# A change to a kernel

A Trainium2 kernel in Tile. Each change is traced through the code before it is run; then its result is given, and at the end why.

## The inputs

From the reference program:

~~~python
D_MODEL = 2048
BATCH = 1
SEQ = 256
DEPTH = 2
GRID_W = 64
N_MIXERS = 2
HEAD_DIM = 128
A_HEADS = 16
A_KV_HEADS = 4
ROPE_THETA = 10000.0
A_Q_BLOCK = 128
A_QKV_WIDTH = (A_HEADS + 2 * A_KV_HEADS) * HEAD_DIM
B_GROUPS = ((128, 1), (512, 4), (2048, 16))
B_HEADS_PER_GROUP = 8
B_Q_BLOCK = 64
B_WIDTH = len(B_GROUPS) * B_HEADS_PER_GROUP * HEAD_DIM
B_QKV_WIDTH = 3 * B_WIDTH
REL_BUCKETS = 32
REL_MAX_DISTANCE = 1024
D_FF = 5632
CONV_WIDTH = 3
EPS = 1e-6
NEG_INF = -1e30
N_A_LAYERS = (DEPTH + 1) // 2
N_B_LAYERS = DEPTH // 2
kernel_name = "hybrid_axial_gqa_dilated_convffn_encoder"
_drawn_inputs = setup_inputs
def setup_inputs(seed: int = 0) -> dict:
    key = jax.random.key(seed)
    ks = jax.random.split(key, 16)
    f32 = jnp.float32
    nrm = lambda k, shape, sc: jax.random.normal(k, shape, f32) * sc
    return {
        "x": jax.random.normal(ks[0], (BATCH, SEQ, D_MODEL), f32),
        "a_w_qkv": nrm(ks[1], (N_A_LAYERS, D_MODEL, A_QKV_WIDTH), D_MODEL ** -0.5),
        "a_w_o": nrm(ks[2], (N_A_LAYERS, A_HEADS * HEAD_DIM, D_MODEL), (A_HEADS * HEAD_DIM) ** -0.5),
        "a_q_gain": 1.0 + nrm(ks[3], (N_A_LAYERS, HEAD_DIM), 0.02),
        "a_k_gain": 1.0 + nrm(ks[4], (N_A_LAYERS, HEAD_DIM), 0.02),
        "b_w_qkv": nrm(ks[5], (N_B_LAYERS, D_MODEL, B_QKV_WIDTH), D_MODEL ** -0.5),
        "b_w_o": nrm(ks[6], (N_B_LAYERS, B_WIDTH, D_MODEL), B_WIDTH ** -0.5),
        "rel_bias": nrm(ks[7], (REL_BUCKETS, len(B_GROUPS) * B_HEADS_PER_GROUP), 0.5),
        "mix_norm": 1.0 + nrm(ks[8], (DEPTH, D_MODEL), 0.02),
        "ffn_norm": 1.0 + nrm(ks[9], (DEPTH, D_MODEL), 0.02),
        "w_up": nrm(ks[10], (DEPTH, D_MODEL, 2 * D_FF), D_MODEL ** -0.5),
        "conv_w": nrm(ks[11], (DEPTH, CONV_WIDTH, 2 * D_FF), CONV_WIDTH ** -0.5),
        "conv_b": nrm(ks[12], (DEPTH, 2 * D_FF), 0.01),
        "w_down": nrm(ks[13], (DEPTH, D_FF, D_MODEL), D_FF ** -0.5),
        "final_norm": 1.0 + nrm(ks[14], (D_MODEL,), 0.02),
    }
def setup_inputs(seed=0):
    import zlib
    import numpy as np
    out = dict(_drawn_inputs(seed))
    spreads = {}
    factors = {'a_q_gain': 8.0,
     'a_k_gain': 8.0,
     'mix_norm': 8.0,
     'conv_b': 5.507,
     'final_norm': 21.625,
     'ffn_norm': 4.929,
     'rel_bias': 3.565}
    for name, (base, spread) in spreads.items():
        noise = np.random.default_rng([zlib.crc32(name.encode()), seed]).standard_normal(out[name].shape)
        drawn = base * np.exp(spread * noise) if base else spread * noise
        out[name] = __import__('jax').numpy.asarray(drawn.astype(out[name].dtype))
    for name, factor in factors.items():
        out[name] = (out[name] * factor).astype(out[name].dtype)
    return out
~~~

## The kernel

This version passes the check below. Parts that the changes do not touch are left out, as marked.

~~~python
from contextlib import ExitStack
import concourse.bass as bass
import concourse.tile as tile
from concourse import mybir
from concourse._compat import with_exitstack
F32 = mybir.dt.float32
F32R = mybir.dt.float32r
AF = mybir.ActivationFunctionType
ALU = mybir.AluOpType
AX = mybir.AxisListType
P = 128
D = 2048
NT = 256
NKT = D // P
# ... lines 15 to 19 left out
NRAW, NHL = 4, 4
AHEAD = 60
# ... lines 22 to 25 left out
def tile_encoder(ctx: ExitStack, tc: tile.TileContext, x, xT, w_a, w_ao, q_gain, k_gain, w_b, w_bo,
                 rel_bias, gains, w_up, conv, w_down, final_norm, rope, ident_c, onehot, out):
    nc = tc.nc
    PS = bass.MemoryType.PSUM
    cpool = ctx.enter_context(tc.tile_pool(name="cpool", bufs=1))
    hpool = ctx.enter_context(tc.tile_pool(name="hpool", bufs=1))
    spool = ctx.enter_context(tc.tile_pool(name="spool", bufs=1))
    small = ctx.enter_context(tc.tile_pool(name="small", bufs=2))
    accp = ctx.enter_context(tc.tile_pool(name="accp", bufs=4, space=PS))
    psp = ctx.enter_context(tc.tile_pool(name="psp", bufs=4, space=PS))
    dpool = ctx.enter_context(tc.tile_pool(name="dpool", bufs=1, space=bass.MemoryType.DRAM))
    ident = cpool.tile([P, P], F32, name="ident")
    gain = cpool.tile([P, 4, NKT], F32, name="gain")
# ... lines 39 to 46 stand in the diff
    h = hpool.tile([P, 2, D], F32, name="h")
    uid = [0]
    def nm(s):
        uid[0] += 1
        return f"{s}_{uid[0]}"
    def ps_tile():
        return psp.tile([P, 512], F32, tag="ps", name=nm("ps"))
    turn = [0]
    def copy(o, i):
        turn[0] ^= 1
        if turn[0]:
            nc.scalar.activation(o, i, AF.Copy)
        else:
            nc.vector.tensor_copy(o, i)
    pending, spare, beside = [], [], []
    def start(gen):
        if next(gen, StopIteration) is not StopIteration:
            pending.append(gen)
    def step(mid=False):
        if mid:
            beside[:] = [g for g in beside if next(g, StopIteration) is not StopIteration]
            return
        while pending:
            if next(pending[0], StopIteration) is not StopIteration:
                return
            pending.pop(0)
        if spare and next(spare[0], StopIteration) is StopIteration:
            spare.pop(0)
    def drain(keep=0):
        while len(pending) > keep or beside:
            step(True)
            if len(pending) > keep:
                step()
    def feed(accs, lhs, kg, wap, first, last, by_m=False, pieces=1, mid=None):
        raws, w = [], 2048 // pieces
        for i in range(max(pieces, 2)):
            if pieces < 4 or i % 2 == 0:
                raws.append(spool.tile([P, 2, 512], F32, tag="raw", name=nm("raw"), bufs=NRAW))
            w = min(w, 1024)
            r = raws[-1].rearrange("p a c -> p (a c)")
            k = i % 2 if pieces == 4 else 0
            nc.sync.dma_start(r[:, k * w:(k + 1) * w], wap[:, i * w:(i + 1) * w])
            if mid is not None:
                mid(i)
        def mms(order):
            for m, kt in order:
                (wh, wl), j = hls[kt // 2], kt % 2
                xh, xl = lhs[4 * kg + kt][:2]
                st, sp = first and kt == 0, last and kt == 3
                c = slice(m * P, (m + 1) * P)
                nc.tensor.matmul(accs[m], xh[:, c], wh[:, j, :], start=st, stop=False)
                nc.tensor.matmul(accs[m], xh[:, c], wl[:, j, :], start=False, stop=False)
                nc.tensor.matmul(accs[m], xl[:, c], wh[:, j, :], start=False, stop=sp)
        hls = []
        for s in range(2):
            wh = spool.tile([P, 2, 512], F32R, tag="wh", name=nm("wh"), bufs=NHL)
            wl = spool.tile([P, 2, 512], F32R, tag="wl", name=nm("wl"), bufs=NHL)
            r = raws[s]
            with tc.high_priority(offset=AHEAD):
                for i in range(max(pieces // 2, 1)):
                    c = slice(i, i + 1) if pieces == 4 else slice(0, 2)
                    nc.scalar.activation(wh[:, c], r[:, c], AF.Copy)
                    nc.vector.tensor_tensor(wl[:, c], r[:, c], wh[:, c].bitcast(F32), ALU.subtract)
            hls.append((wh, wl))
            if not by_m:
                for kt in (2 * s, 2 * s + 1):
                    mms([(m, kt) for m in range(2)])
                    step(kt % 2 == 0)
        if by_m:
            mms([(m, kt) for m in range(2) for kt in range(4)])
    def new_acc():
        return [accp.tile([P, 512], F32, tag="acc", name=nm("acc")) for _ in range(2)]
    def project(w, n, lhs, kgs, by_m=False):
        accs = new_acc()
        for i, kg in enumerate(kgs):
            end = i == len(kgs) - 1
            feed(accs, lhs, kg, w[n, kg], i == 0, end, by_m and end)
        return accs
    def project_last(w, n, lhs, kgs, first_done, last_done):
        accs = new_acc()
        for i, kg in enumerate(kgs[:-2]):
            feed(accs, lhs, kg, w[n, kg], i == 0, False)
        tail = []
        for kg in kgs[-2:]:
            hls = []
            for i in range(2):
                raw, wh, wl = (spool.tile([P, 2, 512], dt, tag=t, name=nm(t), bufs=b)
                               for t, dt, b in (("raw", F32, NRAW), ("wh", F32R, NHL), ("wl", F32R, NHL)))
                nc.sync.dma_start(raw.rearrange("p a c -> p (a c)"), w[n, kg][:, i * 1024:(i + 1) * 1024])
                with tc.high_priority(offset=AHEAD):
                    nc.scalar.activation(wh, raw, AF.Copy)
                    nc.vector.tensor_tensor(wl, raw, wh.bitcast(F32), ALU.subtract)
                hls.append((wh, wl))
            tail.append((kg, hls))
        def mms(o, m, cols, kg, hls, first, last):
            for kt in range(4):
                (wh, wl), j = hls[kt // 2], kt % 2
                xh, xl = lhs[4 * kg + kt][:2]
                c = slice(m * P, (m + 1) * P)
                nc.tensor.matmul(o, xh[:, c], wh[:, j, cols], start=first and kt == 0, stop=False)
                nc.tensor.matmul(o, xh[:, c], wl[:, j, cols], start=False, stop=False)
                nc.tensor.matmul(o, xl[:, c], wh[:, j, cols], start=False, stop=last and kt == 3)
        for i, (kg, hls) in enumerate(tail):
            mms(accs[0], 0, slice(0, 512), kg, hls, False, i == 1)
        first_done(accs[0])
        mms(accs[1], 1, slice(0, 512), *tail[0], False, True)
        parts = []
        for a in range(2):
            o = ps_tile()[:, :NT]
            mms(o, 1, slice(a * NT, (a + 1) * NT), *tail[1], True, True)
            parts.append(o)
        last_done(accs[1], parts)
    def project2(w, n0, n1, lhs, kgs, late, first_done, hook=None, cuts=()):
        a0, a1 = new_acc(), new_acc()
        cuts = (0, *cuts, len(kgs) - late, len(kgs))
        for c0, c1 in zip(cuts, cuts[1:]):
            part, end = range(c0, c1), c1 == len(kgs)
            if end:
                drain()
            for accs, n in ((a0, n0), (a1, n1)):
                for i in part:
                    kg = kgs[i]
                    mid = hook and hook(n == n0, kg)
                    feed(accs, lhs, kg, w[n, kg], i == 0, i == len(kgs) - 1,
                         pieces=4 if hook and i < 2 else 2 if hook else 1, mid=mid)
                if end and n == n0:
                    first_done(a0)
        return a1
    def split_in_order(hi, lo, src):
        tc.keep_in_program_order(nc.scalar.activation(hi, src, AF.Copy))
        tc.keep_in_program_order(nc.vector.tensor_tensor(lo, src, hi.bitcast(F32), ALU.subtract))
# ... lines 178 to 184 left out
        nc.scalar.activation(hi, src, AF.Copy, scale=sc)
# ... lines 186 to 188 left out
    def mm3(o, lhsT, rhs, ls, rs, start, stop):
        (lh, ll), (rh, rl) = lhsT, rhs
# ... lines 191 to 193 left out
        nc.tensor.matmul(o, lh[ls], rh[rs], start=start, stop=False)
        nc.tensor.matmul(o, lh[ls], rl[rs], start=False, stop=False)
        nc.tensor.matmul(o, ll[ls], rh[rs], start=False, stop=stop)
    def pair_tile(pool, shape, tag, bufs=1, whole=False):
        if whole:
            return pool.tile(shape, F32, tag=tag + "h", name=nm(tag), bufs=bufs), None
        return tuple(pool.tile(shape, F32R, tag=tag + c, name=nm(tag + c), bufs=bufs) for c in "hl")
    def new_hT(kt):
        t = hpool.tile([P, 2 * NT], F32R, tag=f"x{kt}", name=nm("xh"))
        return t[:, :NT], t[:, NT:], t
    def pair_slot(kt, shape, dt=F32, name="pr"):
        return hpool.tile(shape, dt, tag=f"a{kt // 2}", name=nm(name))
    def new_slots(kts):
        slots = {}
        for kt in kts[::2]:
            t = pair_slot(kt, [P, 4, NT], F32R, "a")
            for j in range(2):
                slots[kt + j] = t[:, 2 * j], t[:, 2 * j + 1]
        return slots
# ... lines 213 to 216 left out
    def quad_tile(pool, tag, bufs=1):
        return pool.tile([P, 4, 8, 32], F32, tag=tag, name=nm("quad"), bufs=bufs)
    def wide_tile(pool, tag, bufs=1):
        return pool.tile([P, 8, P], F32, tag=tag, name=nm("wide"), bufs=bufs)
    def quad_T(quad, at, src):
        nc.vector.transpose(quad[:, :, at, :], src.rearrange("p (x c t) -> p c x t", c=4, t=32))
    def quad_move(o, quad, qcs=QC):
        for q, c in qcs:
            nc.gpsimd.tensor_copy(o[32 * c:32 * c + 32, :, 32 * q:32 * q + 32],
                                  quad[32 * q:32 * q + 32, c])
    def block_T(o, s, b, g):
        rows, cols = slice(32 * g, 32 * g + 32), slice(32 * b, 32 * b + 32)
        nc.vector.transpose(o[cols].rearrange("p a (m t) -> p a m t", m=2)[:, :, :, rows],
                            s[rows].rearrange("p m (a c) -> p a m c", c=P)[:, :, :, cols])
    next_space = [None]
    def late_transpose(hT, n, g, pool, tag):
        def put(kt, src):
            hT[kt] = new_hT(kt)
# ... lines 235 to 241 stand in the diff
                    block_T(t, h[:, :, n * 512:(n + 1) * 512], b, gr)
            yield
            for j in range(4):
                put(4 * n + j, t[:, j, :])
            return
        space, quad_tag, wide_tag = next_space[0]
        src = h[:, :, n * 512:(n + 1) * 512]
        quad, o = quad_tile(space, *quad_tag), wide_tile(space, *wide_tag)
        for m in range(2):
            quad_T(quad, slice(m, 8, 2), src[:, m])
        quad_move(o, quad, BY_POOL)
        yield
        for q, c in BY_ACT:
            nc.scalar.activation(o[32 * c:32 * c + 32, :, 32 * q:32 * q + 32], quad[32 * q:32 * q + 32, c], AF.Copy)
        for q, c in BY_DVE:
            rows, cols = slice(32 * q, 32 * q + 32), slice(32 * c, 32 * c + 32)
            nc.vector.transpose(o[cols, :, rows].rearrange("p (j m) t -> p j m t", m=2),
                                src[rows].rearrange("p m (j c) -> p j m c", c=P)[:, :, :, cols])
        yield
        yield
        for j in range(4):
            if j % 2 == 0:
                yield
            put(4 * n + j, o[:, 2 * j:2 * j + 2].rearrange("p m c -> p (m c)"))
    def rsqrt_mean(dst, ss, n, eps=EPS):
        w = ss.shape[-1]
        ms = small.tile([P, w], F32, tag="ms", name=nm("ms"))
        nc.vector.tensor_scalar(ms, ss, 1.0 / n, eps, op0=ALU.mult, op1=ALU.add)
        nc.gpsimd.tensor_tensor(dst, ms, nhalf[:, :w], ALU.pow)
    warm = spool.tile([P, 2, 512], F32R, tag="wl", name="warm", bufs=NHL)
    nc.vector.memset(warm[:, 0, :].bitcast(F32), 0.0)
    wps = ps_tile()
    for _ in range(NWARM):
        nc.tensor.matmul(wps, warm[:, 0, :P], warm[:, 0, :], start=True, stop=True)
    def finish_rstd(ss):
        tot = small.tile([P, 2], F32, tag="tot", name=nm("tot"))
        nc.vector.tensor_reduce(tot, ss, axis=AX.X, op=ALU.add)
        rstd = small.tile([P, 2], F32, tag="rstd", name=nm("rstd"))
        rsqrt_mean(rstd, tot, D)
        return rstd
    def add_residual(accs, n):
        for m in range(2):
            hs = h[:, m, n * 512:(n + 1) * 512]
            nc.vector.tensor_tensor(hs, accs[m], hs, ALU.add)
# ... lines 286 to 289 left out
    def load_taps(l):
        cr = spool.tile([P, 3, P], F32, tag="cr", name=nm("cr"), bufs=1)
        cw = spool.tile([P, NROW], F32, tag="cw", name=nm("cw"), bufs=1)
# ... lines 293 to 295 left out
        def turn():
            yield
            t = ps_tile()
            for a in range(3):
                w = min(P, NROW - a * P)
                nc.tensor.transpose(t[:, a * P:a * P + w], cr[:w, a, :], ident[:w, :w])
            nc.vector.tensor_copy(cw, t[:, :NROW])
        return cw, turn()
    def evac_scaled(pool, accs, rstd, bufs=2):
        o = pool.tile([P, 2, 512], F32, tag="stg", name=nm("stg"), bufs=bufs)
        for m in range(2):
            nc.scalar.activation(o[:, m, :], accs[m], AF.Copy, scale=rstd[:, m:m + 1])
        return o
# ... lines 309 to 323 stand in the diff
            us = [fp.tile([P, 4, 2, 129], F32, name=nm("u")) for _ in range(3)]
            for u in us:
                nc.gpsimd.memset(u[:, :, 0, P:], 0.0)
            def halves(v):
                return v.rearrange("p (m t) -> p m t", m=2)
            def conv(blk):
                n, u, c = blk
# ... lines 331 to 336 left out
                for j in range(4):
                    cj = halves(c[:, j])
                    for i, o in ((0, 0), (2, 1)):
                        nc.vector.scalar_tensor_tensor(cj, halves(flat[:, j, o:o + NT])[:, ::-1], tap(n, j, i), cj,
                                                       ALU.mult, ALU.add)
                    if j == 1:
                        yield
            def turned(s, u):
                quad = quad_tile(fp, "quad", 2)
                for m in range(2):
                    quad_T(quad, slice(m, 8, 2), s[:, m])
                for q, c in QC:
                    nc.gpsimd.tensor_copy(u[32 * c:32 * c + 32, :, :, 32 * q:32 * q + 32],
                                          quad[32 * q:32 * q + 32, c].rearrange("p (j m) t -> p j m t", m=2))
            def gate_gen(accs, blk, value):
                s = evac_scaled(fp, accs, rstd, 1)
                yield
                if value is None:
# ... lines 355 to 357 left out
                with tc.issue_after(value[4].pop()):
                    turned(s, blk[1])
            def product(value):
                n, u, cv, cg, made, _, _ = value
                yield from conv((n, u, cv))
                made.append(nc.gpsimd.tensor_tensor(cv, cg, cv, ALU.mult).ins)
            def value_gen(accs, blk, gate, last):
                s = evac_scaled(fp, accs, rstd, 1)
                yield
                turned(s, blk[1])
                for _ in range(1 if last else 4):
                    yield
                yield from conv(gate)
                nc.scalar.activation(gate[2], gate[2], AF.Silu)
                if last is not None:
                    yield
                    yield from act_split(last)
# ... lines 375 to 386 stand in the diff
                yield
                yield
                yield from act_split(value)
            def next_u():
# ... lines 391 to 396 stand in the diff
                for p in range(p0, p1):
                    k0 = 4 * (p - p0)
                    slots.update(new_slots(range(k0, k0 + 4)))
                    cg = fp.tile([P, 4, NT], F32, tag="cg", name=nm("cg"))
                    cv = fp.tile([P, 4, NT], F32, tag="cv", name=nm("cv"))
                    gate, value = (p, next_u(), cg), (NPAIR + p, next_u(), cv, cg, [], slots, k0)
                    def gate_done(accs, gate=gate, last_value=last_value):
                        start(gate_gen(accs, gate, last_value))
                    if p == 0:
                        va = project2(w_up[l], 0, NPAIR, hT, kgs, 1, gate_done)
                    else:
                        gate_done(project(w_up[l], p, hT, kgs))
                        va = project(w_up[l], NPAIR + p, hT, kgs)
# ... lines 410 to 416 stand in the diff
                        for m in range(2):
                            cols = slice(n * 512, (n + 1) * 512)
# ... lines 419 to 425 stand in the diff
                        return
# ... lines 427 to 433 stand in the diff
                def root(sc, base):
                    ms = small.tile([P, 1], F32, tag="ms", name=nm("ms"))
                    nc.vector.tensor_scalar(ms, sc, 1.0 / D, base, op0=ALU.mult, op1=ALU.add)
                    r = small.tile([P, 1], F32, tag="rstd", name=nm("rstd"))
                    nc.gpsimd.tensor_tensor(r, ms, nhalf[:, :1], ALU.pow)
                    return r
                outv = out.rearrange("(p m) c -> m p c", m=2)
# ... lines 441 to 447 stand in the diff
                        nc.vector.tensor_scalar(hs, hs, r, None, op0=ALU.mult)
                def send(m, c0, c1, eng):
                    eng.dma_start(outv[m, :, c0:c1], h[:, m, c0:c1])
                def first_out(acc):
                    hs = h[:, 0, 1536:]
                    nc.vector.tensor_tensor(hs, acc, hs, ALU.add)
                    square_into(hs, ss[:, 0, 3:4])
                    r = root(ss[:, 0, 3:4], part[:, 0:1])
                    put(0, 1536, 2048, "fin", r)
# ... lines 457 to 459 left out
                    send(0, 1024, 2048, nc.sync)
                def last_out(acc, parts):
                    hs = h[:, 1, 1536:]
                    nc.vector.tensor_tensor(hs, acc, hs, ALU.add)
                    s2 = small.tile([P, 2], F32, tag="s2", name=nm("s2"), bufs=1)
                    ha, hb = hs[:, :NT], hs[:, NT:]
                    nc.vector.tensor_tensor(ha, parts[0], ha, ALU.add)
# ... lines 467 to 473 stand in the diff
                    put(1, 0, 512, "dve", r)
                    put(1, 512, 1024, "act", r)
                    send(1, 0, 512, nc.sync)
                    send(1, 512, 1024, nc.scalar)
                    put(1, 1024, 1536 + NT, "dve", r)
                    send(1, 1024, 1536, nc.sync)
                    put(1, 1536 + NT, 2048, "fin", r)
# ... lines 481 to 492 stand in the diff
        hTn, ss = {}, new_ss()
        def done(accs, n):
            add_residual(accs, n)
            sumsq_cols(ss, n, junk)
            start(late_transpose(hTn, n, g_next, pool, tag))
        done(project2(w, 0, 1, slots, kgs, late, lambda a: done(a, 0), None, cuts), 1)
        for n in (2, 3):
            done(project(w, n, slots, kgs), n)
        return hTn, ss
    def evac_split(pool, accs, rstd, whole=None):
        hi, lo = pair_tile(pool, [P, 2, 512], "v") if whole is None else (whole, None)
        for m in range(2):
            split_scaled(hi[:, m, :], lo if lo is None else lo[:, m, :], accs[m], rstd[:, m:m + 1])
        return hi, lo
    def heads_T(o, s):
        for hp in range(2):
            if hp:
                yield
            t = ps_tile()
            for j in range(2):
                for m in range(2):
                    i = 2 * hp + j
                    nc.tensor.transpose(t[:, j * NT + m * P:j * NT + (m + 1) * P],
                                        s[:, m, i * P:(i + 1) * P], ident)
            hi, lo = (v[:, 2 * hp:2 * hp + 2, :].rearrange("p a c -> p (a c)") for v in o)
            with tc.high_priority(offset=AHEAD):
                split(hi, lo, t)
    def heads_T_dve(o, s, pool, tag):
        hi, lo = o
        t = hi if lo is None else pool.tile([P, 4, NT], F32, tag=tag, name=nm("tT"))
# ... lines 523 to 527 left out
        if lo is not None:
            split(hi, lo, t)
    def mixer_a():
        with tc.tile_pool(name="apool", bufs=1) as ap:
# ... lines 532 to 538 left out
            def tables():
                nc.sync.dma_start(rp, rope)
                for i, (nme, g) in enumerate((("k", k_gain), ("q", q_gain))):
# ... lines 542 to 544 left out
                    st = ap.tile([P, 2, P], F32, name="st_" + nme)
# ... lines 546 to 553 left out
            def load_xT(n):
                xt = ap.tile([P, 4, NT], F32, tag=("qTh", "qTl", "vh", "vl")[n], name=nm("xt"))
                def load(j0, j1):
                    nc.sync.dma_start(xt[:, j0:j1, :], xT[:, 4 * n + j0:4 * n + j1, :])
                def prep(j):
                    kt = 4 * n + j
# ... lines 560 to 567 left out
                def mid(i):
# ... lines 569 to 590 left out
            def qk_post(accs, which, keep, scale=1.0, spread=False):
                s = evac_scaled(ap, accs, rstd[0], 1)
                ct, st = tabs[which]
# ... lines 594 to 596 left out
                t2 = ap.tile([P, 2, 512], F32, tag="t2", name=nm("t2"))
# ... lines 598 to 621 left out
            slots = {}
# ... lines 623 to 680 left out
            def times_v(g, i, pTs):
                at = 4 * g + i
                first = next(pTs)
# ... lines 684 to 696 left out
            def turn_pair(i, prs):
                quad = pair_slot(16 + i, [P, 4, 8, 32], name="quad")
# ... lines 699 to 702 left out
            def by_transfer(g, i, prs):
                quad = yield from turn_pair(i, prs)
# ... lines 705 to 710 left out
                o = pair_slot(20 + i, [P, 4, 8, 32], name="wide")
                for c in range(4):
                    nc.sync.dma_start(o[32 * c:32 * c + 32].rearrange("a q x t -> a q (x t)"),
                                      bass.AP(tensor=there.tensor, offset=there.offset + 256 * c,
                                              ap=[[1024, 32], [32768, 4], [1, 256]]))
                for _ in range(4 if g < 2 else 3):
                    yield
                def pTs():
                    for j in range(2):
                        pT = new_pT()
                        split_in_order(*(t.rearrange("p x (q t) -> p q x t", q=4) for t in pT),
# ... lines 722 to 724 left out
            def by_copies(g, i, prs):
                quad = yield from turn_pair(i, prs)
                o = pair_slot(20 + i, [P, 8, P], name="wide")
                quad_move(o, quad)
                for _ in range(3):
                    yield
                def pTs():
                    for j in range(2):
                        pT = new_pT()
                        split_in_order(*pT, o[:, 4 * j:4 * j + 4])
                        yield pT
                yield from times_v(g, i, pTs())
            def by_identity(g, i, prs):
                def pTs():
                    for j in range(2):
                        t = ps_tile().rearrange("p (x c) -> p x c", c=P)
                        for m in range(2):
                            for kt in range(2):
                                nc.tensor.transpose(t[:, 2 * m + kt, :], prs[j][:, m, kt * P:(kt + 1) * P], ident)
                        pT = new_pT()
                        split(*pT, t)
                        yield pT
                yield
                yield
                yield from times_v(g, i, pTs())
            for g in range(4):
# ... lines 751 to 779 stand in the diff
            next_space[0] = bp, ("stg", 2), ("vl", 1)
            drain(1)
            step()
            rstd = finish_rstd(ss_in)
            slots = {}
            kgs = list(range(4))
            btg = [bp.tile([P, 4, P], F32, name=f"btg{g}") for g in range(2)]
            def lines(first, start):
                return bass.AP(tensor=scr.tensor, offset=scr.offset + first * 1024 + start - (P - 1),
                               ap=[[1, P], [1024, 4], [1, P]])
            def biases(hf, g):
                if g == 0:
                    bt0 = bp.tile([P, 4, 2, NT], F32, tag="bt0", name=nm("bt0"))
                    for m in range(2):
                        for b in range(2):
                            rho, sig = divmod(255 + b - m, 2)
                            nc.gpsimd.dma_start(bt0[:, :, m, b * P:(b + 1) * P],
                                                lines(4 * hf, 1023 - sig * 256 - rho))
                    return [bt0[:, i].rearrange("p m (b c) -> p m b c", b=2)[:, :, :, ::-1] for i in range(4)]
                bt = btg[g - 1]
                nc.gpsimd.dma_start(bt, lines(8 * g + 4 * hf, 1023 - 256 * (g + 1) - 127))
# ... lines 801 to 803 left out
            for hf in range(2):
# ... lines 805 to 814 left out
                def s_gen(g, accs, kT, bts, nmx=nmx, lsum=lsum, nmv=nmv, probs=probs, e=e):
                    qs = evac_scaled(bp, accs, rstd)
                    qT = pair_tile(bp, [P, 4, NT], "qT", 1, g > 0)
# ... lines 818 to 861 left out
                def value_stage(hf=hf, probs=probs, e=e, vs=vs):
# ... lines 863 to 912 left out
                    for n in range(2):
                        quad = new_quad()
# ... lines 915 to 919 left out
                    for n in (2, 3):
                        i = 2 * (n - 2)
                        quad = new_quad()
# ... lines 923 to 968 left out
def _constants():
# ... lines 970 to 979 left out
    oh = np.zeros((P, 1024), np.float32)
# ... lines 981 to 988 left out
    return rope, np.eye(P, dtype=np.float32), oh
# ... lines 990 to 992 left out
def kernel(**inputs):
# ... lines 994 to 998 left out
    rope, eye, oh = _constants()
# ... lines 1000 to 1024 left out
    for name, v in ins:
        v = np.ascontiguousarray(v)
        arrays[f"in_{name}_dram"] = v
        args.append(nc.dram_tensor(f"in_{name}_dram", v.shape, mybir.dt.from_np(v.dtype), kind="ExternalInput").ap())
    args.append(nc.dram_tensor("out_0_dram", (NT, D), F32, kind="ExternalOutput").ap())
# ... lines 1030 to 1033 left out
~~~

## The check

Each version is built for the chip and then run in the instruction-level simulator with its race detector on. The run must end, and the outputs must be finite and agree with the reference within bounds. A version can fail by a data race, a semaphore race, a deadlock, NaN or inf, wrong values, a read of memory that it has not written, or a refusal by the build. The simulator fills memory that was never written with NaN and refuses most reads of bytes that still belong to an earlier tile. Tile gives a tile its slot at its first write; tiles of one tag take their slots in the order in which the code first writes them, while other ready work may be reordered; a deadlock over slots is found when the kernel is built.

## Change 1, to the kernel above

~~~diff
--- before.py
+++ after.py
@@ -39,8 +39,6 @@
     nhalf = cpool.tile([P, 8], F32, name="nhalf")
     act0 = cpool.tile([P, 8], F32, name="act0")
     nc.gpsimd.memset(nhalf, -0.5)
-    ones = cpool.tile([P, P], F32, name="ones")
-    nc.gpsimd.memset(ones, 1.0)
     nc.scalar.dma_start(gain, gains)
     nc.scalar.activation(act0, nhalf, AF.Copy)
     nc.gpsimd.dma_start(ident, ident_c)
@@ -235,7 +233,7 @@
             split_scaled(*hT[kt][:2], src, gain[:, g, kt:kt + 1])
         yield
         if n < 3:
-            t = pool.tile([P, 4, NT], F32, tag=tag, name=nm("tT"))
+            t = pool.tile([P, 4, NT], F32, tag=tag, name=nm("tT"), bufs=1)
             for b in range(4):
                 yield
                 for gr in range(4):
@@ -309,15 +307,19 @@
     def ffn(l, hT, ss_in, cw, g_next, last, side=None):
         with tc.tile_pool(name=nm("fpool"), bufs=1) as fp:
             junk = junk_of(fp)
-            next_space[0] = fp, ("quad", 2), ("tT", 1)
+            next_space[0] = fp, ("quad", 2), ("cv", 1)
             drain(1)
             step()
             rstd = finish_rstd(ss_in)
             part = small.tile([P, 2], F32, tag="part", name=nm("part"), bufs=1)
             hTn, ss = {}, new_ss()
-            if last:
-                fin = fp.tile([P, D], F32, name="fin")
-                nc.gpsimd.dma_start(fin, final_norm.partition_broadcast(P))
+            fins = []
+            def fin(c0, c1):
+                return fins[c0 // 512][:, c0 % 512:(c1 - 1) % 512 + 1]
+            def load_fin():
+                for n in range(4):
+                    fins.append(hpool.tile([P, 512], F32, tag=f"x{n}", name=nm("fin")))
+                    nc.gpsimd.dma_start(fins[n], final_norm[n * 512:(n + 1) * 512].partition_broadcast(P))
             def tap(n, j, i):
                 k = 16 * n + 4 * (0, 2, 1, 3)[i] + j
                 return cw[:, k:k + 1]
@@ -375,12 +377,102 @@
             def act_split(value):
                 slots, k0 = value[5:]
                 cv = value[2]
+                if k0 // 4 in fast:
+                    slots[-1 - k0 // 4] = combined(cv, k0)
+                    yield
+                    return
                 for j in range(4):
                     hi, lo = slots[k0 + j]
                     tc.keep_in_program_order(nc.scalar.activation(hi, cv[:, j, :], AF.Copy))
                     nc.vector.tensor_tensor(lo, cv[:, j, :], hi.bitcast(F32), ALU.subtract)
                     if j == 1:
                         yield
+            def combined(cv, k0):
+                v = cv.rearrange("p (b j) (m t) -> p b j m t", b=2, m=2)
+                st = fp.tile([P, 4, 2, P], F32, tag="sum", name=nm("st"), bufs=3)
+                a11, a21, a12, a22 = v[:, 0, :, 0], v[:, 0, :, 1], v[:, 1, :, 0], v[:, 1, :, 1]
+                for o, x, y in ((0, a21, a22), (2, a21, a11), (1, a11, st[:, 0]), (3, a12, st[:, 1])):
+                    nc.vector.tensor_tensor(st[:, o], x, y, ALU.subtract)
+                own = [pair_slot(k0 + 2 * i, [P, 4, 2, P], F32R, "s") for i in range(2)]
+                sx = fp.tile([P, 6, 2, P], F32R, tag="sx", name=nm("sx"), bufs=2)
+                hA, lA, hB, lB = sx[:, 0:2], sx[:, 2:4], sx[:, 4], sx[:, 5]
+                split_in_order(*own, st)
+                split_in_order(hA, lA, v[:, :, :, 0])
+                split_in_order(hB, lB, a22)
+                pick = {1: (hA[:, 0], lA[:, 0]), 2: (hA[:, 1], lA[:, 1]), 4: (hB, lB)}
+                for q, i in ((5, 0), (6, 1), (7, 2), (3, 3)):
+                    pick[q] = own[0][:, i], own[1][:, i]
+                return pick
+            def fast_unit(acc, pick, wap0, wap1, begun, first, end):
+                def load(wap, i):
+                    r = spool.tile([P, 2, 512], F32, tag="raw", name=nm("raw"), bufs=NRAW)
+                    nc.sync.dma_start(r.rearrange("p a c -> p (a c)"), wap[:, i * 1024:(i + 1) * 1024])
+                    return r
+                def new_sum():
+                    return fp.tile([P, 2, 512], F32, tag="sum", name=nm("sum"), bufs=3)
+                b11, b12, b22, b21 = load(wap0, 0), load(wap1, 0), load(wap1, 1), load(wap0, 1)
+                with tc.high_priority(offset=2 * AHEAD):
+                    t1 = new_sum()
+                    nc.gpsimd.tensor_tensor(t1, b11, b12, ALU.add)
+                    nc.vector.tensor_tensor(b12, b12, b22, ALU.add)
+                    t2 = new_sum()
+                    nc.vector.tensor_tensor(t2, b11, b12, ALU.add)
+                    t4 = new_sum()
+                    nc.gpsimd.tensor_tensor(t4, t2, b21, ALU.add)
+                for i, (q, r) in enumerate(((1, b11), (2, b21), (5, t1), (3, b22), (7, b12), (6, t2), (4, t4))):
+                    wh = spool.tile([P, 2, 512], F32R, tag="wh", name=nm("wh"), bufs=NHL)
+                    wl = spool.tile([P, 2, 512], F32R, tag="wl", name=nm("wl"), bufs=NHL)
+                    with tc.high_priority(offset=AHEAD):
+                        nc.scalar.activation(wh, r, AF.Copy)
+                        nc.vector.tensor_tensor(wl, r, wh.bitcast(F32), ALU.subtract)
+                    xh, xl = pick[q]
+                    for j in range(2):
+                        st = q not in begun and j == 0
+                        sp = q in end and j == 1
+                        nc.tensor.matmul(acc[q], xh[:, j], wh[:, j], start=st, stop=False)
+                        nc.tensor.matmul(acc[q], xh[:, j], wl[:, j], start=False, stop=False)
+                        nc.tensor.matmul(acc[q], xl[:, j], wh[:, j], start=False, stop=sp)
+                    begun.add(q)
+                    step(i % 2 == 0)
+            def fold(acc, n0, n1):
+                def hs(m, n):
+                    return h[:, m, n * 512:(n + 1) * 512]
+                tt, pool = nc.vector.tensor_tensor, nc.gpsimd.tensor_tensor
+                one, two = (fp.tile([P, 2, 512], F32, tag="quad", name=nm("fold"), bufs=2) for _ in range(2))
+                a, v, w, c = one[:, 0], one[:, 1], two[:, 0], two[:, 1]
+                nc.scalar.activation(a, acc[1], AF.Copy)
+                tt(v, acc[6], a, ALU.subtract)
+                pool(hs(0, n0), hs(0, n0), a, ALU.add)
+                tt(w, acc[7], v, ALU.add)
+                tt(c, acc[5], v, ALU.add)
+                pool(hs(0, n1), hs(0, n1), c, ALU.add)
+                tt(v, acc[5], w, ALU.add)
+                pool(hs(1, n0), hs(1, n0), w, ALU.subtract)
+                pool(hs(1, n1), hs(1, n1), v, ALU.add)
+            def fast_accs():
+                (a2, a4), (a3, a8) = new_acc(), new_acc()
+                acc = {q: ps_tile() for q in (1, 5, 6, 7)}
+                acc.update({2: a2, 3: a3, 4: a4, 8: a8})
+                return acc
+            def pair(wd, ns, lhs, order, done):
+                acc, begun = fast_accs(), set()
+                sides = [acc[2], acc[4]], [acc[3], acc[8]]
+                fasts = [kg for kg, side in order if side is None]
+                for i, (kg, side) in enumerate(order):
+                    if kg == order[-1][0] and not any(k == kg for k, _ in order[:i]):
+                        drain()
+                    if side is None:
+                        fast_unit(acc, lhs[-1 - kg], wd[ns[0], kg], wd[ns[1], kg], begun, kg == fasts[0],
+                                  (1, 5, 6, 7) if kg == fasts[-1] else ())
+                        if kg == fasts[-1]:
+                            fold(acc, *ns)
+                        continue
+                    mine = ((2, 4), (3, 8))[side]
+                    end = not any(s == side for _, s in order[i + 1:])
+                    feed(sides[side], lhs, kg, wd[ns[side], kg], mine[0] not in begun, end)
+                    begun.update(mine)
+                    if end:
+                        done(sides[side], ns[side])
             def flush(value):
                 yield
                 yield from product(value)
@@ -391,6 +483,7 @@
                 us.append(us.pop(0))
                 return us[0]
             kgs = list(range(4))
+            fast = (0, 2)
             for hf, (p0, p1) in enumerate(HALVES):
                 slots = {}
                 last_value = None
@@ -410,7 +503,7 @@
                     start(value_gen(va, value, gate, last_value))
                     last_value = value
                     if p == 1 and side is not None:
-                        spare.append(side())
+                        spare.append(side(fp))
                 start(flush(last_value))
                 def done(accs, n):
                     if hf == 1 and last:
@@ -419,7 +512,7 @@
                             hs = h[:, m, cols]
                             nc.vector.tensor_tensor(hs, accs[m], hs, ALU.add)
                             nc.scalar.activation(junk(), hs, AF.Square, accum_out=ss[:, m, n:n + 1])
-                            nc.gpsimd.tensor_tensor(hs, hs, fin[:, cols], ALU.mult)
+                            nc.gpsimd.tensor_tensor(hs, hs, fin(n * 512, (n + 1) * 512), ALU.mult)
                         if n == 2:
                             nc.vector.tensor_reduce(part, ss[:, :, :3], axis=AX.X, op=ALU.add)
                             nc.vector.tensor_scalar(part, part, 1.0 / D, EPS, op0=ALU.mult, op1=ALU.add)
@@ -427,7 +520,7 @@
                     add_residual(accs, n)
                     if hf == 1:
                         sumsq_cols(ss, n, junk)
-                        start(late_transpose(hTn, n, g_next, fp, "tT"))
+                        start(late_transpose(hTn, n, g_next, fp, "cg"))
                 def square_into(hs, sc):
                     nc.vector.scalar_tensor_tensor(junk()[:, :hs.shape[-1]], hs, 1.0, hs, ALU.mult, ALU.mult,
                                                    accum_out=sc)
@@ -441,7 +534,7 @@
                 def put(m, c0, c1, how, r):
                     hs = h[:, m, c0:c1]
                     if how == "fin":
-                        nc.vector.scalar_tensor_tensor(hs, hs, r, fin[:, c0:c1], ALU.mult, ALU.mult)
+                        nc.vector.scalar_tensor_tensor(hs, hs, r, fin(c0, c1), ALU.mult, ALU.mult)
                     elif how == "act":
                         nc.scalar.activation(hs, hs, AF.Copy, scale=r)
                     else:
@@ -467,7 +560,7 @@
                     square_into(ha, s2[:, 0:1])
                     base = small.tile([P, 1], F32, tag="base", name=nm("base"), bufs=1)
                     nc.vector.tensor_scalar(base, s2[:, 0:1], 1.0 / D, part[:, 1:2], op0=ALU.mult, op1=ALU.add)
-                    nc.gpsimd.tensor_tensor(ha, ha, fin[:, 1536:1536 + NT], ALU.mult)
+                    nc.gpsimd.tensor_tensor(ha, ha, fin(1536, 1536 + NT), ALU.mult)
                     nc.vector.tensor_tensor(hb, parts[1], hb, ALU.add)
                     square_into(hb, s2[:, 1:2])
                     r = root(s2[:, 1:2], base)
@@ -481,12 +574,36 @@
                     send(1, 1536, 2048, nc.sync)
                 np_ = p1 - p0
                 wd = w_down[l][:, p0:p1]
-                done(project2(wd, 0, 1, slots, list(range(np_)), 1, lambda a: done(a, 0)), 1)
-                for n in (2, 3):
-                    if last and hf == 1 and n == 3:
-                        project_last(wd, n, slots, list(range(np_)), first_out, last_out)
+                if last and hf == 1:
+                    load_fin()
+                for n0, n1 in ((0, 1), (2, 3)):
+                    if last and hf == 1 and n0 == 2:
+                        acc, begun = {q: ps_tile() for q in (1, 5, 6, 7)}, set()
+                        (acc[2], acc[4]), (acc[3], _) = new_acc(), new_acc()
+                        for kg in fast:
+                            fast_unit(acc, slots[-1 - kg], wd[n0, kg], wd[n1, kg], begun, kg == fast[0],
+                                      range(1, 8) if kg == fast[-1] else ())
+                        fold(acc, n0, n1)
+                        for q, m, n in ((2, 0, n0), (3, 0, n1), (4, 1, n0)):
+                            hs = h[:, m, n * 512:(n + 1) * 512]
+                            nc.vector.tensor_tensor(hs, acc[q], hs, ALU.add)
+                        rest = [kg for kg in range(np_) if kg not in fast]
+                        done(project(wd, n0, slots, rest), n0)
+                        project_last(wd, n1, slots, rest, first_out, last_out)
                     else:
-                        done(project(wd, n, slots, list(range(np_))), n)
+                        rest = [kg for kg in range(np_) if kg not in fast]
+                        order = [(rest[0], 0), (rest[0], 1)]
+                        if hf == 1 and n0 == 2:
+                            order.pop()
+                        for i, kg in enumerate(rest[1:]):
+                            if i < len(fast):
+                                order.append((fast[i], None))
+                            order.append((kg, 0))
+                            if hf == 0 or n0 == 0:
+                                order.append((kg, 1))
+                        if hf == 1 and n0 == 2:
+                            order += [(kg, 1) for kg in rest]
+                        pair(wd, (n0, n1), slots, order, done)
             assert not spare
         return hTn, ss
     def out_proj(w, slots, kgs, late, g_next, junk, pool, tag, cuts=()):
@@ -751,29 +868,27 @@
                 start(attend(g, project(w_a, g, hT, kgs)))
             return *out_proj(w_ao, slots, kgs, 1, 1, junk, ap, "t2", (2,)), cw
     scr = dpool.tile([24, 1024], F32, name="scr")
-    def bias_lines():
-        with tc.tile_pool(name="lpool", bufs=1) as lp:
-            oc = lp.tile([P, 1024], F32, name="oc")
-            nc.gpsimd.dma_start(oc, onehot)
-            oh = lp.tile([P, 1024], F32R, name="oh")
-            rb = lp.tile([P, 24], F32, name="rb")
-            nc.gpsimd.memset(rb, 0.0)
-            nc.gpsimd.memset(rb[32:33, :], -1e30)
-            nc.gpsimd.dma_start(rb[:32, :], rel_bias)
-            nc.gpsimd.tensor_copy(oh, oc)
-            rh, rl = (lp.tile([P, 24], F32R, name=t) for t in ("rh", "rl"))
-            nc.gpsimd.tensor_copy(rh, rb)
-            nc.gpsimd.tensor_tensor(rl, rb, rh.bitcast(F32), ALU.subtract)
-            ln = lp.tile([P, 1024], F32, name="ln")
-            for c in range(2):
-                for _ in range(2):
-                    yield
-                t = ps_tile()
-                for part in (rh, rl):
-                    nc.tensor.matmul(t[:24, :], part, oh[:, c * 512:(c + 1) * 512], start=part is rh, stop=part is rl)
-                nc.vector.tensor_copy(ln[:24, (1 - c) * 512:(2 - c) * 512][:, ::-1], t[:24, :])
-            yield
-            nc.gpsimd.dma_start(scr, ln[:24, :])
+    def bias_lines(lp):
+        oc, oh, ln = (lp.tile([P, 1024], dt, tag="sum", name=nm(t), bufs=3)
+                      for t, dt in (("oc", F32), ("oh", F32R), ("ln", F32)))
+        nc.gpsimd.dma_start(oc, onehot)
+        rb = lp.tile([P, 24], F32, name="rb")
+        nc.gpsimd.memset(rb, 0.0)
+        nc.gpsimd.memset(rb[32:33, :], -1e30)
+        nc.gpsimd.dma_start(rb[:32, :], rel_bias)
+        nc.gpsimd.tensor_copy(oh, oc)
+        rh, rl = (lp.tile([P, 24], F32R, name=t) for t in ("rh", "rl"))
+        nc.gpsimd.tensor_copy(rh, rb)
+        nc.gpsimd.tensor_tensor(rl, rb, rh.bitcast(F32), ALU.subtract)
+        for c in range(2):
+            for _ in range(2):
+                yield
+            t = ps_tile()
+            for part in (rh, rl):
+                nc.tensor.matmul(t[:24, :], part, oh[:, c * 512:(c + 1) * 512], start=part is rh, stop=part is rl)
+            nc.vector.tensor_copy(ln[:24, (1 - c) * 512:(2 - c) * 512][:, ::-1], t[:24, :])
+        yield
+        nc.gpsimd.dma_start(scr, ln[:24, :])
     def mixer_b(hT, ss_in):
         with tc.tile_pool(name="bpool", bufs=1) as bp:
             junk = junk_of(bp)
~~~

### Trace

1. The diff, in order:
 - `ones` is removed from `cpool`.
 - `late_transpose` pins `bufs=1`.
 - `ffn` changes `next_space` to tag "cv". `fin` becomes four [P,512] tiles in `hpool` tags x0..x3.
 - `act_split` gains a fast branch. New helpers are `combined` (tags "sum", "sx", a{k}), `fast_unit` (tags raw, sum, wh, wl), `fold` (tag quad), `fast_accs` (4 "ps" and 4 "acc" banks) and `pair` (orders feeds and fast units).
 - `fast = (0, 2)`; `spare` gets `side(fp)`; late transposes use tag "cg".
 - The down projection runs on column pairs (0,1) and (2,3), with a separate branch for the last one.
 - `bias_lines(lp)` puts oc, oh and ln in tag "sum".

2. Is the seven-product algebra right? `st` holds s0=a21-a22, s2=a21-a11, s1=a11-s0, s3=a12-s1. The weights become t1=b11+b12, b12'=b12+b22, t2=b11+b12', t4=t2+b21. The products are P1=a11·b11, P2=a12·b21, P3=s3·b22, P4=a22·t4, P5=s0·t1, P6=s1·t2, P7=s2·b12'.
 - C12 = P5+P6-P1+P3 reduces to a11b12+a12b22.
 - `w` = P7+P6-P1 = -a21b11+a22(b11+b12+b22), so P4-w = a21b11+a22b21.
 - P5+w = a21b12+a22b22.
 `fold` adds a, c, -w and v to matching places, and the sides add acc 2, 4, 3. The values agree.

3. Shapes and engines. `hA` = sx[:,0:2] is [P,2,2,128], the same as `v[:,:,:,0]`; hA[:,0] is a11 and hA[:,1] is a12. `xh[:, j]` is [P,128] and `wh[:, j]` is [P,512], one bank. In `fold`, every Vector instruction has one PSUM input (`tt(v, acc[6], a, ...)`), which matters because the Trainium skill's PSUM page says a second PSUM input reads as zeros. The Pool adds touch only `h` and `one`/`two`, all SBUF. Legal.

4. Final norm tiles. `fin(1536, 2048)` gives fins[3][:, 0:512], `fin(1792, 2048)` gives 256:512, and `fin(1536, 1792)` gives 0:256. `load_fin` is traced after all up projections, so the x0..x3 tiles it replaces have all their readers traced. Those readers need weights and accumulators, nothing from a later Pool instruction. Closed.

5. Can the "sum" tag and the "ps" tag lock each other? `bias_lines` takes a ps bank and writes ln, while a fast unit holds four ps banks until `fold`. The generator has five yields and is appended at p == 1. Each feed makes two real steps, so one p makes 16, and the gate and value generators use about ten. The side work therefore ends around p = 2 or 3, before `pair` is traced. The 11 pairs are split by `HALVES`, whose line is left out; any near-even split serves.

6. Are activations traced before `pair` reads them? Taking five groups in a half, rest = [1,3,4] and the order is (1,0),(1,1),(0,None),(3,0),(3,1),(2,None),(4,0),(4,1). Group 3 is split inside group 4's `value_gen`. Before (3,0) there are 2+2 steps from feeds and 3 from the fast unit, seven in all; the old order gave six from three feeds. Group 4 is covered by `drain()` at its first use. With six groups the margins are wider. `slots[-1]` and `slots[-3]` are set by earlier value generators.

7. PSUM start flags in the ordinary order. The first two entries are (rest[0],0) and (rest[0],1), and `begun` is empty. `feed(..., mine[0] not in begun, end)` passes first=True for acc 2 and 4, then for 3 and 8. The later fast unit sees 2, 3, 4 in `begun` and opens only 1, 5, 6, 7 with start=True. All eight banks are opened once.

8. The same in the altered order. `if hf == 1 and n0 == 2: order.pop()` removes (rest[0],1). For layer 0, `last` is false, so the test `last and hf == 1 and n0 == 2` fails and this else branch runs. The five-group order becomes (1,0),(0,None),(3,0),(2,None),(4,0),(1,1),(3,1),(4,1).
 - (1,0): begun = {2,4}.
 - (0,None): `fast_unit` loops over q = 1,2,5,3,7,6,4 and runs `begun.add(q)` each time, so 3 is in `begun`. Its own first matmul to acc[3] had start=True. There is no q = 8.
 - (1,1): mine = (3, 8), and `mine[0] not in begun` tests only 3, so it is False. `feed` gets first=False for both accumulators: `st = first and kt == 0` is False for accs[0]=acc[3], which is right, and for accs[1]=acc[8], which is wrong.
 So does anything else open acc[8]? `fast_accs` only allocates it through `new_acc()`, and `fold` does not touch it. No line does. The six-group case has the same form.

9. What those matmuls meet. acc[8] is a new tile of tag "acc" in a bank used many times by earlier projections, including the (0,1) pair. Those wrote all 128 partitions and 512 columns, so the bits are set there. The Trainium skill's PSUM page states that a matmul without `first_mm` accumulates where the bit is set. The first `nc.tensor.matmul(accs[1], ..., start=False)` thus adds to the previous tile's sums, bytes the new tile has never written. The simulator follows these bits and refuses a read of bytes still belonging to an earlier tile. If it did not count the accumulate as such a read, `done` would add a stale projection to `h[:, 1, 1536:2048]`, giving wrong values.

10. Remaining places. In the last branch no side-1 feed follows: acc 1..7 are opened and closed inside `fast_unit` with `end` = range(1, 8), the unused fourth bank is never written, and `project` and `project_last` open their own banks. `fast_unit` loads four raw tiles into four slots and alters b12 only after t1 has read it. The quad tag keeps its 4096 bytes per slot. No SBUF total can be formed, as many lines are left out.

11. Weighing: the missing start on acc[8] is certain on every schedule and is met in layer 0's second half, columns (2,3). Nothing earlier in the run was found at fault. The forecast is a refused read of an earlier tile's PSUM data, with finite wrong values as the alternative.

Verdict before the run: it reads memory that it has not written, or goes out of bounds (chance of passing: 5 in 100).

### Result

The version read memory that it had not written, or went out of bounds.

~~~text
RuntimeError: Attempt to read data for psum tensor acc_1524_8196 (id: 138) accessed memory that's potentially conflicting with
  - acc_1430_7713 (line 116, id: 130)
~~~

## Trying a fix

Step 8 found it: `acc_1524` is likely `acc[8]` of columns (2, 3) in layer 0's second half, accumulated unopened over `acc_1430`, id 130 against 138. One flag serves two accumulators, although `acc[3]` is already open; each needs its own test.

~~~diff
--- before.py
+++ after.py
@@ -76,5 +76,5 @@
             if len(pending) > keep:
                 step()
-    def feed(accs, lhs, kg, wap, first, last, by_m=False, pieces=1, mid=None):
+    def feed(accs, lhs, kg, wap, first, last, by_m=False, pieces=1, mid=None, opened=()):
         raws, w = [], 2048 // pieces
         for i in range(max(pieces, 2)):
@@ -91,5 +91,5 @@
                 (wh, wl), j = hls[kt // 2], kt % 2
                 xh, xl = lhs[4 * kg + kt][:2]
-                st, sp = first and kt == 0, last and kt == 3
+                st, sp = first and kt == 0 and m not in opened, last and kt == 3
                 c = slice(m * P, (m + 1) * P)
                 nc.tensor.matmul(accs[m], xh[:, c], wh[:, j, :], start=st, stop=False)
@@ -470,5 +470,6 @@
                     mine = ((2, 4), (3, 8))[side]
                     end = not any(s == side for _, s in order[i + 1:])
-                    feed(sides[side], lhs, kg, wd[ns[side], kg], mine[0] not in begun, end)
+                    opened = [m for m in range(2) if mine[m] in begun]
+                    feed(sides[side], lhs, kg, wd[ns[side], kg], True, end, opened=opened)
                     begun.update(mine)
                     if end:
~~~

At (1, 1) `opened` becomes [0]: `acc[3]` keeps its fast sums and `acc[8]` starts with a clear and an overwrite. Later feeds find both open, and other callers keep the empty default. No tile, wait or order changes, so the slots that already built stay as they were. The remaining risk is a second fault after this point, in the second layer or the last branch, whose algebra and flags read correctly. Chance of passing: 85 in 100.

The patched version passed the check.

The pass confirms that opening `acc[8]` by itself, with `acc[3]` left open, removes the refused read, and that no second fault stood behind it for this check; the patched version was not run on a chip. It cures the fault and gives up no overlap and no part of the change. Leaving out `order.pop()` and placing the other side-1 feeds early again would be another place, at the cost of the altered order.

## Why change 1 failed

The Trainium skill's PSUM page gives the rule: a matmul without `first_mm` adds where the bit is set, and earlier matmuls set those bits. On the unrepaired version a chip would likely add stale sums to `h[:, 1, 1536:2048]` without an error (not run). Before the change, `project` and `project2` passed `i == 0` to `feed` for two new accumulators that nothing else wrote, so one flag opened both rightly.

The trace in hindsight. The forecast was right, by the right cause. Step 8 decided it, and it holds when recounted over the five-group order. The result bears on step 9's open doubt: the simulator refused a read, most likely the accumulate itself (the instruction is not printed), so wrong values were not reached. Step 5's "about ten" steps and the split by `HALVES` rest on left-out lines, as does step 8's layer 0 having `last` false, since the call is not printed.

To carry over. When one flag opens several PSUM accumulators and an edit reorders which code writes them first, check each accumulator separately. One that has a bank to itself, and was not set to zero beforehand, needs `start=True` on its own first matmul, and on no later one of the same sum.
